# A change to a kernel

A Trainium2 kernel in raw Bass. Each change is traced through the code before it is run; then its result is given, and at the end why.

## The inputs

From the reference program:

~~~python
D_MODEL = 2048
BATCH = 1
SEQ = 256
DEPTH = 2
SB_HEADS = 4
SB_HEAD_DIM = 128
SB_WIDTH = SB_HEADS * SB_HEAD_DIM
Q_BLOCK = 128
SSD_HEADS = 24
SSD_HEAD_DIM = 64
SSD_WIDTH = SSD_HEADS * SSD_HEAD_DIM
SSD_GROUPS = 4
SSD_STATE = 128
SSD_CONV = 4
SSD_CHUNK = 128
SSD_CONV_CH = SSD_WIDTH + 2 * SSD_GROUPS * SSD_STATE
AB_IN = 3 * SB_WIDTH + SSD_WIDTH + SSD_CONV_CH + SSD_HEADS
AB_SPLITS = [SB_WIDTH, 2 * SB_WIDTH, 3 * SB_WIDTH, 3 * SB_WIDTH + SSD_WIDTH, 3 * SB_WIDTH + SSD_WIDTH + SSD_CONV_CH]
AB_OUT = SB_WIDTH + SSD_WIDTH
LRU_WIDTH = 1536
LRU_BLOCK = 128
LRU_BLOCKS = LRU_WIDTH // LRU_BLOCK
LRU_CONV = 4
LRU_C = 8.0
S5_GROUPS = 32
S5_GROUP_CH = 16
S5_WIDTH = S5_GROUPS * S5_GROUP_CH
S5_STATE = 64
S5_CHUNK = 128
CD_IN = 2 * LRU_WIDTH + S5_WIDTH
CD_OUT = LRU_WIDTH + S5_WIDTH
D_FF = 4096
FFN_CONV = 3
EPS = 1e-6
N_EVEN = (DEPTH + 1) // 2
N_ODD = DEPTH // 2
kernel_name = 'hybrid_sb_ssd_rglru_s5_trunk'
~~~

The reference program's inputs, by name, type and shape:

~~~text
x: float32 [1, 256, 2048]
norm_mix: float32 [2, 2048]
norm_ffn: float32 [2, 2048]
norm_final: float32 [2048]
ab_w_in: float32 [1, 2048, 5656]
ab_conv_w: float32 [1, 4, 2560]
ab_conv_b: float32 [1, 2560]
ab_dt_bias: float32 [1, 24]
ab_a_log: float32 [1, 24]
ab_d_skip: float32 [1, 24]
ab_ssd_norm: float32 [1, 1536]
ab_w_out: float32 [1, 2048, 2048]
cd_w_in: float32 [1, 2048, 3584]
cd_conv_w: float32 [1, 4, 1536]
cd_conv_b: float32 [1, 1536]
cd_w_a: float32 [1, 12, 128, 128]
cd_b_a: float32 [1, 1536]
cd_w_i: float32 [1, 12, 128, 128]
cd_b_i: float32 [1, 1536]
cd_lambda: float32 [1, 1536]
cd_log_dt: float32 [1, 32]
cd_a_re: float32 [1, 32, 64]
cd_a_im: float32 [1, 32, 64]
cd_b_re: float32 [1, 32, 64, 16]
cd_b_im: float32 [1, 32, 64, 16]
cd_c_re: float32 [1, 32, 16, 64]
cd_c_im: float32 [1, 32, 16, 64]
cd_d_skip: float32 [1, 512]
cd_w_glu: float32 [1, 512, 512]
cd_b_glu: float32 [1, 512]
cd_w_out: float32 [1, 2048, 2048]
ffn_w_up: float32 [2, 2048, 8192]
ffn_conv_w: float32 [2, 3, 4096]
ffn_conv_b: float32 [2, 4096]
ffn_w_down: float32 [2, 4096, 2048]
~~~

## The kernel

This version passes the check below. Parts that the changes do not touch are left out, as marked.

~~~python
from contextlib import ExitStack
import concourse.bass as bass
from concourse import mybir
ALU = mybir.AluOpType
ACT = mybir.ActivationFunctionType
F32 = mybir.dt.float32
F32R = mybir.dt.float32r
P = 128
TOK = 256
TT = TOK // P
D = 2048
KT = D // P
COLS = 512
FT = COLS // P
HK = 2
RING = 4
EPS = 1e-6
SB_HEADS, SB_DH = 4, 128
SSD_HEADS, SSD_P, SSD_GROUPS, SSD_N, SSD_CONV = 24, 64, 4, 128, 4
SSD_W = SSD_HEADS * SSD_P
XT = SSD_W // P
RH = SSD_HEADS // SSD_GROUPS
LRU_W, LRU_CONV, LRU_C = 1536, 4, 8.0
LT = LRU_W // P
# ... lines 25 to 28 left out
DFF, FFN_CONV = 4096, 3
HT = DFF // P
# ... lines 31 to 43 left out
NPARAM = _at
# ... lines 45 to 67 left out
PER_GROUP = KT // HK
DT_UNITS = 2
CHUNKS = D // COLS
AB_UNITS = sum(DT_UNITS if k == "dt" else PER_GROUP for k, _ in AB_GROUPS)
CD_UNITS = PER_GROUP * len(CD_GROUPS)
CD_STEPS = GATE_AT[-1] + 7
OUT_UNITS = CHUNKS * PER_GROUP
UP_ITERS = DFF // COLS
UP_UNITS = UP_ITERS * 2 * PER_GROUP
DOWN_PER = HT // HK
DOWN_UNITS = CHUNKS * DOWN_PER
U_AB = 0
U_OUT0 = U_AB + AB_UNITS
U_UP0 = U_OUT0 + OUT_UNITS
U_DOWN0 = U_UP0 + UP_UNITS
U_CD = U_DOWN0 + DOWN_UNITS
U_OUT1 = U_CD + CD_UNITS
U_UP1 = U_OUT1 + OUT_UNITS
U_DOWN1 = U_UP1 + UP_UNITS
U_END = U_DOWN1 + DOWN_UNITS
AB_ACCS = sum({"dt": 1, "v": TT}.get(k, FT) for k, _ in AB_GROUPS)
CD_ACCS = FT * len(CD_GROUPS)
OUT_ACCS = CHUNKS * TT
UP_ACCS = UP_ITERS * 2 * FT
A_AB = 0
A_OUT0 = A_AB + AB_ACCS
A_UP0 = A_OUT0 + OUT_ACCS
A_DOWN0 = A_UP0 + UP_ACCS
A_CD = A_DOWN0 + OUT_ACCS
A_OUT1 = A_CD + CD_ACCS
A_UP1 = A_OUT1 + OUT_ACCS
A_DOWN1 = A_UP1 + UP_ACCS
A_END = A_DOWN1 + OUT_ACCS
# ... lines 101 to 103 left out
D_DOWN0 = D_OUT0 + CHUNKS
D_CD = D_DOWN0 + CHUNKS
D_OUT1 = D_CD + (FT - 1) * len(CD_GROUPS)
D_DOWN1 = D_OUT1 + CHUNKS
A_NORM = [0, A_UP0, A_CD, A_UP1, A_END]
H_AB = 0
H_UP0 = H_AB + AB_ACCS - TT
H_CD = H_UP0 + 2 * UP_ITERS
H_UP1 = H_CD + CD_ACCS
GELU_C = 0.7978845608028654
GELU_K = 0.044715
TWO_PI = (6.28125, 0.0019350051879882812, 3.01991598196e-07)
ROUND = 12582912.0
def trunk(nc, t, out):
    def at(name, shape, dtype, offset):
        return nc.alloc_sbuf_tensor_at(name, shape, dtype, offset=offset)
    KB = 1024
    base = 16512
    raw = at("raw", [P, RING, HK * COLS], F32, base)
    w_hi = at("w_hi", [P, RING, HK * COLS], F32R, base + 16 * KB)
    w_lo = at("w_lo", [P, RING, HK * COLS], F32R, base + 32 * KB)
    res = at("res", [P, TT, D], F32, base + 48 * KB)
    y = at("y", [P, KT, 2, TOK], F32R, base + 64 * KB)
    hff = at("hff", [P, HT, 2, TOK], F32R, base + 96 * KB)
    cat = hff
    mix2 = base + 128 * KB
    xn = at("xn", [P, TT, D], F32, mix2)
    c0 = base + 160 * KB
    params = at("params", [P, NPARAM], F32, c0)
    ident = at("ident", [P, P], F32, c0 + 2304)
    ones = at("ones", [P, P], F32, c0 + 2304 + 512)
# ... lines 135 to 141 stand in the diff
    c8 = at("c8", [P, LT], F32, c1 + 384)
    parity = at("parity", [P, 2], F32, c1 + 448)[:, :]
    strips = at("strips", [P, 8], F32, c1 + 480)[:, :]
# ... lines 145 to 149 left out
    tmp = at("tmp", [P, FT, TOK], F32, mix1 + 32 * KB)
# ... lines 151 to 183 left out
    g_fin = at("g_fin", [P, D], F32, mix1)
    with ExitStack() as ctx:
        ps = ctx.enter_context(nc.psum_tensor("ps", [P, 8, COLS], F32))
        def sem(name):
            return ctx.enter_context(nc.semaphore(name))
        raw_loaded = [sem(f"raw_loaded{n}") for n in range(RING)]
        hi_ready, lo_ready, unit_used = sem("hi_ready"), sem("lo_ready"), sem("unit_used")
        acc_done, acc_free, half_copied = sem("acc_done"), sem("acc_free"), sem("half_copied")
        x_loaded, rows_loaded, small_loaded = sem("x_loaded"), sem("rows_loaded"), sem("small_loaded")
# ... lines 193 to 199 stand in the diff
        xtap0, xconv, xact, z_act = sem("xtap0"), sem("xconv"), sem("xact"), sem("z_act")
        dt_abs, dt_exp, dt_w, dt_ln, dt_a, cs_ready = (
            sem("dt_abs"), sem("dt_exp"), sem("dt_w"), sem("dt_ln"), sem("dt_a"), sem("cs_ready"))
        cs_turned, cs_t_ready, x_turned, xdt_ready = (
            sem("cs_turned"), sem("cs_t_ready"), sem("x_turned"), sem("xdt_ready"))
        cb_done, cb_free, cs_spread, decay_ready, decay_cut, m_ready, yh_done, ys_ready = (
            sem("cb_done"), sem("cb_free"), sem("cs_spread"), sem("decay_ready"), sem("decay_cut"),
            sem("m_ready"), sem("yh_done"), sem("ys_ready"))
        sq_ready, sq_summed, gn_ms, gn_sd, gn_rstd = (
            sem("sq_ready"), sem("sq_summed"), sem("gn_ms"), sem("gn_sd"), sem("gn_rstd"))
        o_ready, o_hi, o_lo = sem("o_ready"), sem("o_hi"), sem("o_lo")
        zs_done, ln_ready, sp_ready, sp_cut, zs_full, w_exp, w_cut, att_done = (
            sem("zs_done"), sem("ln_ready"), sem("sp_ready"), sem("sp_cut"),
# ... lines 213 to 227 left out
        gfin_loaded, out_ready, stored = sem("gfin_loaded"), sem("out_ready"), sem("stored")
# ... lines 229 to 238 left out
        def plus(n, it, per):
            return n if it is None else it * per + n
        def flat(b):
            return b[:, :, :].rearrange("p a b -> p (a b)")
        def pcol(name, n):
            return params[:, COL[name] + n:COL[name] + n + 1]
        block = ctx.enter_context(nc.Block())
        @block.sync
        def _(sp):
# ... lines 248 to 267 left out
            def out_proj(u, w, per):
                with sp.Fori(0, CHUNKS) as i:
                    for k in range(per):
                        load(u + k, w[:, HK * k:HK * k + HK, bass.ds(i * COLS, COLS)], i, per)
            def up_proj(u, w):
                with sp.Fori(0, UP_ITERS) as i:
                    for part in range(2):
                        for k in range(PER_GROUP):
                            load(u + part * PER_GROUP + k,
                                 w[:, HK * k:HK * k + HK, bass.ds(i * COLS + (1 - part) * DFF, COLS)],
                                 i, 2 * PER_GROUP)
            x_rows = t["x"][0].rearrange("(tt p) d -> p tt d", p=P)
            for tt in range(TT):
                sp.dma_start(res[:, tt, :], x_rows[:, tt, :]).then_inc(x_loaded, 16)
# ... lines 282 to 285 left out
            in_proj(U_CD, w_cd, CD_GROUPS)
            out_proj(U_OUT1, w_out[1], PER_GROUP)
            up_proj(U_UP1, w_up[1])
            out_proj(U_DOWN1, w_down[1], DOWN_PER)
        @block.tensor
        def _(pe):
            def unit(u, it=None, per=0):
# ... lines 293 to 303 stand in the diff
                        pe.matmul(ps[:, bank0 + f, :], half(w_hi, u)[:, kk, cols],
                                  y[:, kt, :, :].rearrange("p a b -> p (a b)"),
                                  start=kt == 0, stop=False)
                        mm = pe.matmul(ps[:, bank0 + f, 0:TOK], half(w_lo, u)[:, kk, cols], y[:, kt, 0, :],
                                       start=False, stop=kt == KT - 1)
                mm.then_inc(unit_used, 1)
            def tm_unit(u, k, per_acc, lhs, banks, it=None, per=0):
                unit(u, it, per)
                for tt in range(TT):
                    for kk in range(HK):
                        kt = HK * k + kk
                        hi = lhs[:, kt, 0, tt * P:tt * P + P]
                        lo = lhs[:, kt, 1, tt * P:tt * P + P]
                        pe.matmul(banks(tt), hi, half(w_hi, u)[:, kk, :], start=kt == 0, stop=False)
                        pe.matmul(banks(tt), hi, half(w_lo, u)[:, kk, :], start=False, stop=False)
                        mm = pe.matmul(banks(tt), lo, half(w_hi, u)[:, kk, :], start=False,
                                       stop=kt == HK * per_acc - 1)
                    if k == per_acc - 1 and tt < TT - 1:
                        mm.then_inc(acc_done, 1)
                mm.then_inc(unit_used, 1)
            def dt_units(u, a):
                for k in range(DT_UNITS):
                    unit(u + k)
                    if k == 0:
                        pe.wait_ge(acc_free, a - FT + 1)
                    for kk in range(KT // 2):
                        kt = k * KT // 2 + kk
                        w = [parts[:, (u + k) % RING, kk * P:kk * P + P] for parts in (w_hi, w_lo)]
                        pe.matmul(ps[:, a % FT, :], w[0], y[:, kt, :, :].rearrange("p a b -> p (a b)"),
# ... lines 333 to 363 stand in the diff
                for n in range(PT):
                    rows = min(P, NPARAM - n * P)
                    mm = pe.transpose(ps[:, n // 4, (n % 4) * P:(n % 4) * P + rows], prow[0:rows, n, :],
                                      ident[0:rows, 0:rows])
                mm.then_inc(rows_turned, 1)
                pe.wait_ge(params_ready, 1)
            def turn_dt():
                pe.wait_ge(cs_ready, 1)
                for tt in range(TT):
                    pe.transpose(ps[:, 4, tt * 32:tt * 32 + SSD_HEADS], dts[:, tt * P:tt * P + P],
                                 ident[0:SSD_HEADS, 0:SSD_HEADS])
                    mm = pe.transpose(ps[:, 4, 64 + tt * 32:64 + tt * 32 + SSD_HEADS], cs[:, tt * P:tt * P + P],
                                      ident[0:SSD_HEADS, 0:SSD_HEADS])
                mm.then_inc(cs_turned, 1)
            def turn_x(n):
                if n == 0:
                    pe.wait_ge(xact, 5)
                tt, q = n % TT, n // TT
                if n >= 2:
                    pe.wait_ge(xdt_ready, n - 1)
                for j in range(4):
                    mm = pe.transpose(ps[:, 5 + n % 2, j * P:j * P + P],
                                      xbc[:, 4 * q + j, tt * P:tt * P + P], ident[:, :])
                mm.then_inc(x_turned, 1)
            def ssd_spread(n):
# ... lines 389 to 401 left out
                for j in range(2):
                    h = 2 * n + j
                    mm = pe.matmul(ps[:, 5, j * TOK:j * TOK + TOK],
# ... lines 405 to 466 left out
            def mix_ab():
                u, a, m = U_AB, A_AB, 0
                for kind, _ in AB_GROUPS:
                    if kind == "dt":
                        dt_units(u, a)
                        u, a, m = u + DT_UNITS, a + 1, m + DT_UNITS
                        continue
                    if kind == "v":
                        pe.wait_ge(acc_free, a - 2)
                    for k in range(PER_GROUP):
# ... lines 477 to 491 stand in the diff
                        kt = HK * k + kk
                        cols = slice(f * P, f * P + P)
                        pe.matmul(ps[:, bank[f], :], half(w_hi, u)[:, kk, cols],
                                  y[:, kt, :, :].rearrange("p a b -> p (a b)"), start=kt == 0, stop=False)
                        mm = pe.matmul(ps[:, bank[f], 0:TOK], half(w_lo, u)[:, kk, cols], y[:, kt, 0, :],
                                       start=False, stop=kt == KT - 1)
                    if k == PER_GROUP - 1 and f < FT - 1:
                        mm.then_inc(acc_done, 1)
# ... lines 500 to 505 stand in the diff
                                          b_pad[:, ri, 4 * q:4 * q + 4, :, :].rearrange("p a b c -> p (a b c)"),
                                          ident[:, :])
                for ri in range(2):
                    for q in range(UT):
                        mm = pe.transpose(ps[:, 6 + ri, q * P:q * P + P],
                                          c_pad[:, ri, q, :, :].rearrange("p a b -> p (a b)"), ident[:, :])
                mm.then_inc(s5_turned, 1)
# ... lines 513 to 523 left out
            def s5_in(j):
                q, jj = j // 4, j % 4
                rows = slice(32 * jj, 32 * jj + 32)
# ... lines 527 to 531 left out
                for ri in range(2):
                    mm = pe.matmul(ps[:, 6, ri * TOK:ri * TOK + TOK], bb[rows, ri, q, :], ut[rows, q, :],
                                   start=ri == 0, stop=True, skip_group_check=True)
                mm.then_inc(bu_done, 1)
            def s5_out(j):
                q, jj = j // 4, j % 4
                rows = slice(32 * jj, 32 * jj + 32)
# ... lines 539 to 541 left out
                for ri in range(2):
                    mm = pe.matmul(ps[rows, 7, 0:TOK], cc[:, ri, q, rows], st[:, j % 2, ri, :],
                                   start=ri == 0, stop=ri == 1)
                mm.then_inc(y5_done, 1)
            def glu():
                pe.wait_ge(glu_in, 1)
                pe.wait_ge(glu_loaded, 16)
                for f in range(UT):
                    for k in range(UT):
                        mm = pe.matmul(ps[:, 4 + f, 0:TOK], w_glu[:, k, f * P:f * P + P], ut[:, k, :],
# ... lines 552 to 558 stand in the diff
                        s5_out(j)
                    if m == at_:
                        s5_in(j)
                for g, at_ in enumerate(LRU_AT):
                    if m == at_ + 5:
                        gates(g, (0, 1))
# ... lines 565 to 576 stand in the diff
                kt = HK * k + HK
                if kt <= SB_HEADS:
# ... lines 579 to 584 stand in the diff
                    pe.wait_ge(o_lo, XT + kt)
                else:
                    pe.wait_ge(g5_lo, kt - LT)
# ... lines 588 to 605 stand in the diff
            def link(ins):
                chain[0] += 1
                ins.then_inc(a_chain, 1)
                act.wait_ge(a_chain, chain[0])
            def split(u, it=None, per=0):
                if u >= U_END and it is None:
                    return
                act.wait_ge(raw_loaded[u % RING], plus(16 * (u // RING + 1), it, 16 * per // RING))
# ... lines 614 to 627 stand in the diff
                    for k in range(PER_GROUP - 1):
                        split(u + k + RING, i, 2 * PER_GROUP)
                    act.wait_ge(unit_used, i * 2 * PER_GROUP + (u + PER_GROUP))
                    act.activation(tmp[:, :, :], ps[:, 0:FT, TOK:2 * TOK], ACT.Copy).then_inc(half_copied, 1)
                    split(u + PER_GROUP - 1 + RING, i, 2 * PER_GROUP)
                    act.wait_ge(ffn_conv, i + (done + 1))
                    act.activation(cv[:, :, :], cv[:, :, :], ACT.Silu).then_inc(ffn_act, 1)
                    for k in range(PER_GROUP, 2 * PER_GROUP - 1):
                        split(u + k + RING, i, 2 * PER_GROUP)
                    act.wait_ge(unit_used, i * 2 * PER_GROUP + (u + 2 * PER_GROUP))
                    act.activation(ffn_tv[:, :, :], ps[:, FT:2 * FT, TOK:2 * TOK], ACT.Copy).then_inc(half_copied, 1)
                    split(u + 2 * PER_GROUP - 1 + RING, i, 2 * PER_GROUP)
                    act.wait_ge(ffn_h, i + (done + 1))
                    act.activation(hff[:, bass.ds(i * FT, FT), 0, :], ffn_v[:, :, :], ACT.Copy).then_inc(ffn_hi, 1)
# ... lines 642 to 663 stand in the diff
                    dims = " ".join("abc"[:len(src.shape)])
                    flat = src.rearrange(f"{dims} -> ({dims})").rearrange("(r p) -> r p", p=P)
                    act.dma_start(prow[p:p + m, tile, :], flat[r:r + m, :]).then_inc(rows_loaded, 16)
                act.dma_start(tiny[0:SSD_HEADS, 16:17], t["ab_dt_bias"].rearrange("a h -> h a")).then_inc(small_loaded, 16)
                act.dma_start(tiny[0:SSD_HEADS, 17:18], t["ab_a_log"].rearrange("a h -> h a")).then_inc(small_loaded, 16)
# ... lines 669 to 693 left out
            def ab_step(m):
                for g, at_ in enumerate(CONV_AT):
                    if m == at_ + 1:
# ... lines 697 to 699 left out
                        for f in range(FT):
                            n = FT * g + f
                            ins = act.activation(cv[:, f, :], xbc[:, n, :], ACT.Identity, bias=pcol("ab_conv_b", n),
                                                 scale=pcol("ab_conv_w", (SSD_CONV - 1) * 20 + n))
# ... lines 704 to 732 left out
                for q in range(XT // FT):
                    if m == GNORM_AT + 4 + q:
                        for n in range(FT * q, FT * q + FT):
                            act.wait_ge(o_ready, n + 1)
                            act.activation(cat[:, SB_HEADS + n, 0, :], zg[:, n, :], ACT.Copy).then_inc(o_hi, 1)
# ... lines 738 to 743 left out
            def group(kind, u, a, d, step=None):
                per = DT_UNITS if kind == "dt" else PER_GROUP
                for k in range(per):
                    if k == per - 1 and kind != "v":
                        for f in range(1 if kind == "dt" else FT):
                            if kind == "dt" or f == FT - 1:
                                act.wait_ge(unit_used, u + per)
                            else:
                                act.wait_ge(acc_done, d + f + 1)
                            act.activation(tmp[:, (a + f) % FT, :], ps[:, (a + f) % FT, TOK:2 * TOK], ACT.Copy,
                                           scale=SB_DH ** -0.5 if kind == "q" else 1.0).then_inc(half_copied, 1)
                    split(u + k + RING)
                    if step is not None:
                        step(k)
                return u + per, a + {"dt": 1, "v": TT}.get(kind, FT), d + D_OF.get(kind, FT - 1)
            def mix_ab():
                u, a, d, m = U_AB, A_AB, D_AB, 0
                for kind, _ in AB_GROUPS:
                    u, a, d = group(kind, u, a, d, lambda k: ab_step(m + k))
                    m = u - U_AB
                for h in range(SB_HEADS):
                    act.wait_ge(att_done, h + 1)
                    act.activation(cat[:, h, 0, :], ps[:, 4 + h, 0:TOK], ACT.Copy).then_inc(att_hi, 1)
# ... lines 767 to 812 left out
            def cd_step(m):
                for g, at_ in enumerate(LRU_AT):
                    if m == at_ + 2:
# ... lines 816 to 818 left out
                        for f in range(FT):
                            n = FT * g + f
                            ins = act.activation(cv[:, f, :], xin[:, f, :], ACT.Identity, bias=pcol("cd_conv_b", n),
                                                 scale=pcol("cd_conv_w", (LRU_CONV - 1) * LT + n))
# ... lines 823 to 855 left out
            def mix_cd():
# ... lines 857 to 861 left out
                for f in range(UT):
                    act.wait_ge(glu_done, f + 1)
                    act.activation(s5_gate[:, f, :], ps[:, 4 + f, 0:TOK], ACT.Sigmoid,
                                   bias=pcol("cd_b_glu", f)).then_inc(glu_act, 1)
                for f in range(UT):
                    act.wait_ge(g5_ready, f + 1)
                    act.activation(cat[:, LT + f, 0, :], ut[:, f, :], ACT.Copy).then_inc(g5_hi, 1)
            param_loads()
            for n in range(RING):
# ... lines 871 to 896 stand in the diff
            def mark(ins):
                made[0] += 1
                return ins.then_inc(v_chain, 1)
            def join():
                dve.wait_ge(v_chain, made[0] if base_at[0] is None else base_at[0] + made[0])
            def link(ins):
                mark(ins)
                join()
            def split(u, it=None, per=0):
                if u >= U_END and it is None:
                    return
                dve.wait_ge(hi_ready, plus(u + 1, it, per))
                dve.tensor_tensor(w_lo[:, u % RING, :], raw[:, u % RING, :], w_hi[:, u % RING, :],
                                  ALU.subtract).then_inc(lo_ready, 1)
            def out_proj(u, d, per, last=False):
                n = CHUNKS - 1 if last else CHUNKS
                def add(i, cols, banks, done):
                    for tt in range(TT):
                        if tt < TT - 1:
                            dve.wait_ge(acc_done, plus(d + done + 1, i, 1))
                        else:
                            dve.wait_ge(unit_used, plus(u + (done + 1) * per, i, per))
                        r = res[:, tt, cols]
                        dve.tensor_tensor(r, banks(tt), r, ALU.add).then_inc(acc_free, 1)
                with dve.Fori(0, n) as i:
                    for k in range(per - 1):
                        split(u + k + RING, i, per)
                    add(i, bass.ds(i * COLS, COLS), lambda tt: ps[:, bass.ds(i * TT + tt, 1), :], 0)
                    split(u + per - 1 + RING, i, per)
                if last:
                    for k in range(per - RING):
                        split(u + n * per + k + RING)
                    add(None, slice(n * COLS, D), lambda tt: ps[:, n * TT + tt, :], n)
            def up_proj(u, a, h, layer):
                done = UP_ITERS * layer
                per = 2 * PER_GROUP
                chain0 = made[0]
                with dve.Fori(0, UP_ITERS) as i:
                    base_at[0] = i * 2
                    def weight(tap, f):
                        c = COL["ffn_conv_w"] + (layer * FFN_CONV + tap) * HT + f
                        return params[:, bass.ds(i * FT + c, 1)]
                    for k in range(PER_GROUP - 1):
                        split(u + k + RING, i, per)
                    dve.wait_ge(half_copied, i * 2 + (h + 1))
                    for f in range(FT):
                        dve.tensor_tensor(ffn_g[:, f, :], ps[:, f, 0:TOK], tmp[:, f, :], ALU.add).then_inc(acc_free, 1)
                    dve.wait_ge(acc_free, i * 2 * FT + (a + FT))
                    for f in range(FT):
                        bias = params[:, bass.ds(i * FT + (COL["ffn_conv_b"] + layer * HT + f), 1)]
                        ins = dve.tensor_scalar(cv[:, f, :], ffn_g[:, f, :], weight(2, f), bias, ALU.mult, ALU.add)
                    link(ins)
                    for lag in (1, 2):
                        for f in range(FT):
                            c = cv[:, f, lag:TOK]
                            ins = dve.scalar_tensor_tensor(out=c, in0=ffn_g[:, f, 0:TOK - lag], scalar=weight(2 - lag, f),
# ... lines 953 to 960 stand in the diff
                        dve.tensor_tensor(ffn_v[:, f, :], ps[:, FT + f, 0:TOK], ffn_tv[:, f, :], ALU.add
                                          ).then_inc(acc_free, 1)
                    dve.wait_ge(ffn_act, i + (done + 1))
                    dve.wait_ge(acc_free, i * 2 * FT + (a + 2 * FT))
                    dve.tensor_tensor(ffn_v[:, :, :], ffn_v[:, :, :], cv[:, :, :], ALU.mult).then_inc(ffn_h, 1)
                    split(u + per - 1 + RING, i, per)
                    dve.wait_ge(ffn_hi, i + (done + 1))
                    dve.tensor_tensor(hff[:, bass.ds(i * FT, FT), 1, :], ffn_v[:, :, :],
                                      hff[:, bass.ds(i * FT, FT), 0, :], ALU.subtract).then_inc(ffn_lo, 1)
                assert made[0] - chain0 == 2
# ... lines 971 to 998 stand in the diff
                dve.wait_ge(rows_turned, 1)
                dve.tensor_copy(params[:, 0:COLS], ps[:, 0, :])
                dve.tensor_copy(params[:, COLS:NPARAM], ps[:, 1, 0:NPARAM - COLS]).then_inc(params_ready, 1)
                dve.wait_ge(params_ready, 1)
                dve.wait_ge(consts_ready, 5)
                link(dve.reduce_sum(parity, strips.rearrange("p (k g) -> p g k", g=2), axis=mybir.AxisListType.X))
            def group(kind, u, a, d, h, dst, step=None):
                per = DT_UNITS if kind == "dt" else PER_GROUP
                for k in range(per):
                    if k == per - 1:
                        if kind == "v":
                            for tt in range(TT):
                                if tt < TT - 1:
                                    dve.wait_ge(acc_done, d + tt + 1)
                                else:
                                    dve.wait_ge(unit_used, u + per)
                                dve.tensor_copy(dst(tt), ps[:, (a + tt) % FT, :]).then_inc(acc_free, 1)
                        else:
                            for f in range(1 if kind == "dt" else FT):
                                dve.wait_ge(half_copied, h + f + 1)
                                rows = slice(0, SSD_HEADS) if kind == "dt" else slice(0, P)
                                dve.scalar_tensor_tensor(
                                    out=dst(f), in0=ps[rows, (a + f) % FT, 0:TOK],
                                    scalar=SB_DH ** -0.5 if kind == "q" else 1.0, in1=tmp[rows, (a + f) % FT, :],
                                    op0=ALU.mult, op1=ALU.add).then_inc(acc_free, 1)
                    split(u + k + RING)
                    if step is not None:
                        step(k)
                a += {"dt": 1, "v": TT}.get(kind, FT)
                d += D_OF.get(kind, FT - 1)
                h += {"dt": 1, "v": 0}.get(kind, FT)
                dve.wait_ge(acc_free, a)
# ... lines 1031 to 1328 left out
            def s5_skip(q):
                dve.wait_ge(y5_done, 4 * (q + 1))
                dve.scalar_tensor_tensor(out=ut[:, q, :], in0=ut[:, q, :], scalar=pcol("cd_d_skip", q),
                                         in1=ps[:, 7, 0:TOK], op0=ALU.mult, op1=ALU.add).then_inc(y5_ready, 1)
# ... lines 1333 to 1339 stand in the diff
                        s5_states(j)
                    if m == at_ + S5_OUT + 1 and j % 4 == 3:
                        s5_skip(j // 4)
# ... lines 1343 to 1362 left out
            def mix_cd():
                u, a, d, h = U_CD, A_CD, D_CD, H_CD
                for n, (kind, _) in enumerate(CD_GROUPS):
                    dst = ut if kind == "u" else xin
# ... lines 1367 to 1393 left out
            def link(ins):
                mark(ins)
                pool.wait_ge(g_chain, chain[0])
# ... lines 1397 to 1495 left out
~~~

## The check

Each version is built for the chip and then run in the instruction-level simulator with its race detector on. The run must end, and the outputs must be finite and agree with the reference within bounds. A version can fail by a data race, a semaphore race, a deadlock, NaN or inf, wrong values, a read of memory that it has not written, or a refusal by the build. The simulator fills memory that was never written with NaN and refuses most reads of bytes that still belong to an earlier tile. The race detector takes semaphore waits and drains, with what follows from them, as order. Queue order serves between TensorE's matmuls and transposes, except in the row-tile case below; on another engine it does not order a compute instruction's write after an earlier compute instruction's read, whatever the distance. It also counts as data races, when nothing orders them, two engines on one PSUM bank and 32-partition quadrant, reads included; two matmuls from different row tiles of one tiling mode into one bank and quadrant; and two Pool instructions in which different Q7 cores both read or both write the same 16 partitions, the cores being counted from each operand's start partition. A wait on an engine's compute instruction covers its earlier compute instructions. Most reads of SBUF or PSUM bytes last written under another tensor's name are refused, padding included.

## Change 1, to the kernel above

~~~diff
--- before.py
+++ after.py
@@ -135,7 +135,8 @@
     neg_ones = at("neg_ones", [P, P], F32, c0 + 2304 + 1024)
     neg_tri = at("neg_tri", [P, P], F32, c0 + 2304 + 1536)
     s5p = at("s5p", [P, 26, ST], F32, c0 + 4352)
-    tiny = at("tiny", [P, 64], F32, c0 + 6016)
+    tiny = at("tiny", [P, 56], F32, c0 + 6016)
+    ssq = at("ssq", [P, TT, CHUNKS], F32, c0 + 6240)
     c1 = c0 + 6272
     dt_t = at("dt_t", [P, TT, SSD_HEADS], F32, c1)
     cs_t = at("cs_t", [P, TT, SSD_HEADS], F32, c1 + 192)
@@ -193,7 +194,8 @@
         consts_ready, rows_turned, params_ready = sem("consts_ready"), sem("rows_turned"), sem("params_ready")
         v_chain, a_chain, g_chain = sem("v_chain"), sem("a_chain"), sem("g_chain")
         ssq_ready, ms_ready, sd_ready = sem("ssq_ready"), sem("ms_ready"), sem("sd_ready")
-        rstd_ready, xn_ready, turned = sem("rstd_ready"), sem("xn_ready"), sem("turned")
+        rstd_ready, xn0_ready, xn1_ready, turned = (
+            sem("rstd_ready"), sem("xn0_ready"), sem("xn1_ready"), sem("turned"))
         y_hi_ready, y_lo_ready = sem("y_hi_ready"), sem("y_lo_ready")
         ffn_conv, ffn_act, ffn_h, ffn_hi, ffn_lo = (
             sem("ffn_conv"), sem("ffn_act"), sem("ffn_h"), sem("ffn_hi"), sem("ffn_lo"))
@@ -293,11 +295,13 @@
                 pe.wait_ge(lo_ready, plus(u + 1, it, per))
             def half(parts, u):
                 return parts[:, u % RING, :].rearrange("p (k n) -> p k n", k=HK)
-            def fm_unit(u, k, a, bank0, free_lag, it=None, per=0, aper=0):
+            def fm_unit(u, k, a, bank0, free_lag, it, per, aper, n):
                 unit(u, it, per)
                 for f in range(FT):
+                    if bank0 == 0:
+                        y_made(n, k, f)
                     if k == 0:
-                        pe.wait_ge(acc_free, plus(a + f + 1 - free_lag, it, aper)) if a + f + 1 > free_lag else None
+                        pe.wait_ge(acc_free, plus(a + f + 1 - free_lag, it, aper))
                     for kk in range(HK):
                         kt = HK * k + kk
                         cols = slice(f * P, f * P + P)
@@ -333,31 +337,34 @@
                                   start=kt == 0, stop=False)
                         mm = pe.matmul(ps[:, a % FT, 0:TOK], w[1], y[:, kt, 0, :], start=False, stop=kt == KT - 1)
                     mm.then_inc(unit_used, 1)
-            def out_proj(u, a, per, lhs, ready=None):
-                pe.wait_ge(acc_free, a)
+            def out_proj(u, a, per, lhs, ready, free):
+                pe.wait_ge(acc_free, free)
                 with pe.Fori(0, CHUNKS) as i:
                     def banks(tt):
                         return ps[:, bass.ds(i * TT + tt, 1), :]
                     for k in range(per):
-                        if ready is not None:
-                            ready(k)
+                        ready(k)
                         tm_unit(u + k, k, per, lhs, banks, i, per)
-            def up_proj(u, a):
-                pe.wait_ge(acc_free, a)
+            def up_proj(u, a, n):
                 with pe.Fori(0, UP_ITERS) as i:
                     for part in range(2):
                         for k in range(PER_GROUP):
                             fm_unit(u + part * PER_GROUP + k, k, a + part * FT, part * FT, 2 * FT,
-                                    i, 2 * PER_GROUP, 2 * FT)
+                                    i, 2 * PER_GROUP, 2 * FT, n)
             def norm(n):
-                pe.wait_ge(xn_ready, TT * (n + 1))
-                for kt in range(KT):
-                    if kt >= 4:
-                        pe.wait_ge(y_lo_ready, KT * n + kt - 3)
-                    for tt in range(TT):
-                        mm = pe.transpose(ps[:, 4 + kt % 4, tt * P:tt * P + P], xn[:, tt, kt * P:kt * P + P], ident[:, :])
+                for b in range(KT // 2):
+                    if b % 2 == 0:
+                        pe.wait_ge(xn0_ready, CHUNKS * n + b // 2 + 1)
+                        pe.wait_ge(xn1_ready, CHUNKS * n + b // 2 + 1)
+                    for j in range(2):
+                        kt = 2 * b + j
+                        for tt in range(TT):
+                            mm = pe.transpose(ps[:, b, j * TOK + tt * P:j * TOK + tt * P + P],
+                                              xn[:, tt, kt * P:kt * P + P], ident[:, :])
                     mm.then_inc(turned, 1)
-                pe.wait_ge(y_lo_ready, KT * (n + 1))
+            def y_made(n, k, f):
+                if f == 0 or k == 0:
+                    pe.wait_ge(y_lo_ready, KT * n + HK * (f if k == 0 else k) + HK)
             def turn_params():
                 pe.wait_ge(consts_ready, 4)
                 pe.wait_ge(rows_loaded, 16 * len(list(param_pieces())))
@@ -477,15 +484,17 @@
                         if kind == "v":
                             tm_unit(u + k, k, PER_GROUP, y, lambda tt: ps[:, (a + tt) % FT, :])
                         else:
-                            fm_rot(u + k, k, a, [(a + f) % FT for f in range(FT)])
+                            fm_rot(u + k, k, a, [(a + f) % FT for f in range(FT)], 0 if m == 0 else None)
                         ab_step(m + k)
                     u, a, m = u + PER_GROUP, a + (TT if kind == "v" else FT), m + PER_GROUP
                 pe.wait_ge(acc_free, A_OUT0)
                 for h in range(SB_HEADS):
                     attend(h)
-            def fm_rot(u, k, a, bank):
+            def fm_rot(u, k, a, bank, n=None):
                 unit(u)
                 for f in range(FT):
+                    if n is not None:
+                        y_made(n, k, f)
                     if k == 0 and a + f + 1 > FT:
                         pe.wait_ge(acc_free, a + f + 1 - FT)
                     for kk in range(HK):
@@ -500,6 +509,7 @@
                 mm.then_inc(unit_used, 1)
             def s5_turn():
                 pe.wait_ge(s5_pads, 2)
+                pe.wait_ge(y_lo_ready, 3 * KT)
                 for ri in range(2):
                     for q in range(UT):
                         mm = pe.transpose(ps[:, 4 + ri, q * P:q * P + P],
@@ -552,7 +562,7 @@
                                        start=k == 0, stop=k == UT - 1)
                     mm.then_inc(glu_done, 1)
             def cd_step(m):
-                if m == 2:
+                if m == 3:
                     s5_turn()
                 for j, at_ in enumerate(S5_AT):
                     if m == at_ + S5_OUT:
@@ -565,12 +575,11 @@
                     if m == at_ + 6:
                         gates(g, (2, 3))
             def mix_cd():
-                pe.wait_ge(acc_free, A_CD)
                 for n in range(len(CD_GROUPS)):
                     a = A_CD + FT * n
                     for k in range(PER_GROUP):
                         m = PER_GROUP * n + k
-                        fm_rot(U_CD + m, k, a, [(a + f) % FT for f in range(FT)])
+                        fm_rot(U_CD + m, k, a, [(a + f) % FT for f in range(FT)], 2 if n == 0 else None)
                         cd_step(m)
                 glu()
             def ab_ready(k):
@@ -579,6 +588,8 @@
                     pe.wait_ge(att_lo, kt)
                 else:
                     pe.wait_ge(o_lo, kt - SB_HEADS)
+            def ffn_ready(layer, k):
+                pe.wait_ge(ffn_lo, UP_ITERS * layer + HK * k // FT + 1)
             def cd_ready(k):
                 kt = HK * k + HK
                 if kt <= LT:
@@ -588,18 +599,16 @@
             turn_params()
             norm(0)
             mix_ab()
-            out_proj(U_OUT0, A_OUT0, PER_GROUP, cat, ab_ready)
+            out_proj(U_OUT0, A_OUT0, PER_GROUP, cat, ab_ready, A_OUT0)
             norm(1)
-            up_proj(U_UP0, A_UP0)
-            pe.wait_ge(ffn_lo, UP_ITERS)
-            out_proj(U_DOWN0, A_DOWN0, DOWN_PER, hff)
+            up_proj(U_UP0, A_UP0, 1)
+            out_proj(U_DOWN0, A_DOWN0, DOWN_PER, hff, lambda k: ffn_ready(0, k), A_DOWN0 - FT)
             norm(2)
             mix_cd()
-            out_proj(U_OUT1, A_OUT1, PER_GROUP, cat, cd_ready)
+            out_proj(U_OUT1, A_OUT1, PER_GROUP, cat, cd_ready, A_OUT1)
             norm(3)
-            up_proj(U_UP1, A_UP1)
-            pe.wait_ge(ffn_lo, 2 * UP_ITERS)
-            out_proj(U_DOWN1, A_DOWN1, DOWN_PER, hff)
+            up_proj(U_UP1, A_UP1, 3)
+            out_proj(U_DOWN1, A_DOWN1, DOWN_PER, hff, lambda k: ffn_ready(1, k), A_DOWN1 - FT)
         @block.scalar
         def _(act):
             chain = [0]
@@ -614,14 +623,26 @@
                 if u >= RING:
                     act.wait_ge(unit_used, plus(u - RING + 1, it, per))
                 act.activation(w_hi[:, u % RING, :], raw[:, u % RING, :], ACT.Copy).then_inc(hi_ready, 1)
-            def out_proj(u, per, last=False):
+            def squares(i, free, count):
+                if free is not None:
+                    act.wait_ge(acc_free, free)
+                    act.wait_ge(ssq_ready, count)
+                for tt in range(TT):
+                    chunk = slice(i * COLS, (i + 1) * COLS) if isinstance(i, int) else bass.ds(i * COLS, COLS)
+                    column = slice(i, i + 1) if isinstance(i, int) else bass.ds(i, 1)
+                    act.activation(tmp[:, 2 * tt:2 * tt + 2, :].rearrange("p a b -> p (a b)"), res[:, tt, chunk],
+                                   ACT.Square, accum_out=ssq[:, tt, column]).then_inc(ssq_ready, 1)
+            def out_proj(u, a, per, n_norm, last=False):
                 n = CHUNKS - 1 if last else CHUNKS
+                count = TT * CHUNKS * n_norm
                 with act.Fori(0, n) as i:
                     for k in range(per):
                         split(u + k + RING, i, per)
+                    squares(i, i * TT + (a + TT), i * TT + count)
                 if last:
                     for k in range(per - RING):
                         split(u + n * per + k + RING)
+                    squares(n, a + CHUNKS * TT, count + TT * n)
             def up_proj(u, a, layer):
                 done = UP_ITERS * layer
                 with act.Fori(0, UP_ITERS) as i:
@@ -642,22 +663,33 @@
             def norm(n):
                 if n == 0:
                     act.wait_ge(x_loaded, 32)
-                else:
-                    act.wait_ge(acc_free, A_NORM[n])
-                act.activation(xn[:, 0, :], res[:, 0, :], ACT.Square, accum_out=tiny[:, 0:1]).then_inc(ssq_ready, 1)
+                    for i in range(CHUNKS):
+                        if i:
+                            act.wait_ge(ssq_ready, TT * i)
+                        squares(i, None, None)
                 act.wait_ge(ms_ready, n + 1)
                 act.activation(tiny[:, 4:6], tiny[:, 2:4], ACT.Sqrt).then_inc(sd_ready, 1)
                 act.wait_ge(rstd_ready, n + 1)
-                act.activation(xn[:, 0, :], res[:, 0, :], ACT.Copy, scale=tiny[:, 6:7]).then_inc(xn_ready, 1)
                 if n == 4:
                     return
+                def scale(c):
+                    cols = slice(c * COLS, (c + 1) * COLS)
+                    act.activation(xn[:, 0, cols], res[:, 0, cols], ACT.Copy, scale=tiny[:, 6:7]).then_inc(xn0_ready, 1)
+                def highs(b):
+                    act.wait_ge(turned, KT // 2 * n + b + 1)
+                    name = ("norm_mix", "norm_ffn")[n % 2]
+                    for j in range(2):
+                        kt = 2 * b + j
+                        act.activation(y[:, kt, 0, :], ps[:, b, j * TOK:(j + 1) * TOK], ACT.Copy,
+                                       scale=pcol(name, KT * (n // 2) + kt)).then_inc(y_hi_ready, 1)
                 if n == 0:
                     act.wait_ge(params_ready, 1)
-                name = ("norm_mix", "norm_ffn")[n % 2]
-                for kt in range(KT):
-                    act.wait_ge(turned, KT * n + kt + 1)
-                    act.activation(y[:, kt, 0, :], ps[:, 4 + kt % 4, 0:TOK], ACT.Copy,
-                                   scale=pcol(name, KT * (n // 2) + kt)).then_inc(y_hi_ready, 1)
+                scale(0)
+                for c in range(CHUNKS):
+                    if c + 1 < CHUNKS:
+                        scale(c + 1)
+                    highs(2 * c)
+                    highs(2 * c + 1)
             def param_loads():
                 for name, r, tile, p, m in param_pieces():
                     src = t[name]
@@ -871,26 +903,27 @@
                 split(n)
             norm(0)
             mix_ab()
-            out_proj(U_OUT0, PER_GROUP)
+            out_proj(U_OUT0, A_OUT0, PER_GROUP, 1)
             norm(1)
             bc_loads()
             load_gate_weights(0)
             up_proj(U_UP0, A_UP0, 0)
-            out_proj(U_DOWN0, DOWN_PER)
+            out_proj(U_DOWN0, A_DOWN0, DOWN_PER, 2)
             norm(2)
             mix_cd()
-            out_proj(U_OUT1, PER_GROUP)
+            out_proj(U_OUT1, A_OUT1, PER_GROUP, 3)
             norm(3)
             up_proj(U_UP1, A_UP1, 1)
-            out_proj(U_DOWN1, DOWN_PER, last=True)
-            act.wait_ge(acc_free, A_END)
+            out_proj(U_DOWN1, A_DOWN1, DOWN_PER, 4, last=True)
             act.dma_start(g_fin[:, :], t["norm_final"].rearrange("(a d) -> a d", a=1).broadcast_to([P, D])
                           ).then_inc(gfin_loaded, 16)
             norm(4)
             for tt in range(TT):
-                act.wait_ge(out_ready, tt + 1)
-                act.dma_start(out[0, tt * P:tt * P + P, :], xn[:, tt, :]).then_inc(stored, 16)
-            act.wait_ge(stored, 16 * TT)
+                for c in range(CHUNKS):
+                    act.wait_ge(out_ready, CHUNKS * tt + c + 1)
+                    act.dma_start(out[0, tt * P:tt * P + P, c * COLS:(c + 1) * COLS],
+                                  xn[:, tt, c * COLS:(c + 1) * COLS]).then_inc(stored, 16)
+            act.wait_ge(stored, 16 * TT * CHUNKS)
         @block.vector
         def _(dve):
             made, base_at = [0], [None]
@@ -953,8 +986,9 @@
                                                            in1=c, op0=ALU.mult, op1=ALU.add)
                         if lag == 1:
                             link(ins)
+                            split(u + PER_GROUP - 1 + RING, i, per)
                     ins.then_inc(ffn_conv, 1)
-                    for k in range(PER_GROUP - 1, per - 1):
+                    for k in range(PER_GROUP, per - 1):
                         split(u + k + RING, i, per)
                     dve.wait_ge(half_copied, i * 2 + (h + 2))
                     for f in range(FT):
@@ -971,28 +1005,27 @@
                 made[0] = chain0 + 2 * UP_ITERS
                 base_at[0] = None
             def norm(n):
-                if n == 0:
-                    dve.wait_ge(x_loaded, 32)
-                else:
-                    dve.wait_ge(acc_free, A_NORM[n])
-                link(dve.tensor_tensor_reduce(xn[:, 1, :], res[:, 1, :], res[:, 1, :], 1.0, 0.0, ALU.mult, ALU.add,
-                                              accum_out=tiny[:, 1:2]))
-                dve.wait_ge(ssq_ready, n + 1)
+                dve.wait_ge(ssq_ready, TT * CHUNKS * (n + 1))
+                link(dve.reduce_sum(tiny[:, 0:2], ssq[:, :, :], axis=mybir.AxisListType.X))
                 dve.tensor_scalar(tiny[:, 2:4], tiny[:, 0:2], 1.0 / D, EPS, ALU.mult, ALU.add).then_inc(ms_ready, 1)
                 dve.wait_ge(sd_ready, n + 1)
                 dve.reciprocal(tiny[:, 6:8], tiny[:, 4:6]).then_inc(rstd_ready, 1)
                 dve.wait_ge(rstd_ready, n + 1)
-                dve.tensor_scalar(xn[:, 1, :], res[:, 1, :], tiny[:, 7:8], None, ALU.mult).then_inc(xn_ready, 1)
                 if n == 4:
-                    dve.wait_ge(xn_ready, TT * 5)
                     dve.wait_ge(gfin_loaded, 16)
                     for tt in range(TT):
-                        dve.tensor_tensor(xn[:, tt, :], xn[:, tt, :], g_fin[:, :], ALU.mult).then_inc(out_ready, 1)
+                        for c in range(CHUNKS):
+                            cols = slice(c * COLS, (c + 1) * COLS)
+                            dve.scalar_tensor_tensor(out=xn[:, tt, cols], in0=res[:, tt, cols], scalar=tiny[:, 6 + tt:7 + tt],
+                                                     in1=g_fin[:, cols], op0=ALU.mult, op1=ALU.mult).then_inc(out_ready, 1)
                     return
+                for c in range(CHUNKS):
+                    cols = slice(c * COLS, (c + 1) * COLS)
+                    dve.tensor_scalar(xn[:, 1, cols], res[:, 1, cols], tiny[:, 7:8], None, ALU.mult).then_inc(xn1_ready, 1)
                 name = ("norm_mix", "norm_ffn")[n % 2]
                 for kt in range(KT):
                     dve.wait_ge(y_hi_ready, KT * n + kt + 1)
-                    dve.scalar_tensor_tensor(out=y[:, kt, 1, :], in0=ps[:, 4 + kt % 4, 0:TOK],
+                    dve.scalar_tensor_tensor(out=y[:, kt, 1, :], in0=ps[:, kt // 2, kt % 2 * TOK:(kt % 2 + 1) * TOK],
                                              scalar=pcol(name, KT * (n // 2) + kt), in1=y[:, kt, 0, :],
                                              op0=ALU.mult, op1=ALU.subtract).then_inc(y_lo_ready, 1)
             def param_columns():
@@ -1333,7 +1366,7 @@
             def cd_step(m):
                 if m == 0:
                     s5_inputs()
-                if m == 3:
+                if m == 4:
                     s5_matrices()
                 for j, at_ in enumerate(S5_AT):
                     if m == at_ + 1:
~~~

### Trace

1. Hunks in order.
   - `tiny` shrinks to 56 columns and `ssq` is added at c0+6240.
   - `xn_ready` splits into `xn0_ready` and `xn1_ready`.
   - PE `fm_unit` gains `y_made`, and its `acc_free` wait becomes unconditional.
   - PE `out_proj` takes `ready` and `free`; `up_proj` loses its entry wait.
   - PE `norm` uses banks 0 to 7, two kt per bank, and drops its closing `y_lo_ready` wait.
   - `fm_rot` gets `y_made`; `s5_turn` gets a `y_lo_ready` wait and moves to m=3; `s5_matrices` moves to m=4.
   - `ffn_ready` is added.
   - ACT gets `squares` writing `tmp` and `ssq`, and a new `norm` with `scale` and `highs`. The store is cut into chunks.
   - DVE moves one split, reduces `ssq`, scales `xn` by chunk and reads PSUM at `kt // 2`.

2. Space. `tiny` takes 56·4 = 224 bytes, c0+6016 to c0+6240. `ssq` takes 2·4·4 = 32 bytes, ending at c0+6272, which is c1. The fit is exact. Printed uses of `tiny` stay below column 18; uses in the omitted lines cannot be seen.

3. Are all `ssq` columns written before the read? Norm 0 runs `squares(i, None, None)` for i = 0..3 with two increments each, giving 8. DVE waits `TT * CHUNKS * (n + 1)` = 8. For norm 1, ACT's `out_proj` adds 8 more, to 16, and DVE waits 16. The last call runs Fori for i = 0..2, then `squares(n, a + CHUNKS * TT, count + TT * n)` with n = 3, giving 40 for norm 4, which waits 8·5 = 40. The counts agree.

4. Does `squares` read `res` after the adds? In trip i it waits `acc_free` at a+2i+2, so both adds of chunk i are done. Trip 0 gives a+2 and trip 3 gives a+8. Its scratch `tmp` is rewritten each trip. `ssq_ready` at count+2i covers ACT's own earlier `squares` writes, and DVE's projection reads of `tmp` precede the `acc_free` values waited for. `ssq` is rewritten only after ACT waited on `rstd_ready`, which follows DVE's `reduce_sum`. These orders close.

5. Can the new ACT wait on DVE form a cycle? ACT issues all `per` splits of trip i before waiting. DVE's add comes after `per - 1` splits, whose `hi_ready` is supplied. PE's units of chunk i are already split. Then DVE adds and ACT goes on. For the final chunk ACT issues the remaining `per - RING` splits and then waits. There is no cycle.

6. `reduce_sum(tiny[:, 0:2], ssq[:, :, :], axis=X)` takes [P,2,4] to [P,2], all in SBUF. `link` covers the following read. Rewrites of `tiny[:, 2:8]` follow the `sd_ready` and `rstd_ready` waits of the previous norm, and ACT's later `ssq_ready` covers its earlier reads. Shapes and order hold.

7. PE `norm`, n = 0: b = 0 waits for `xn0_ready` 1 and `xn1_ready` 1; b = 2 for 2; b = 6 for 4. ACT's four `scale` calls and DVE's four `tensor_scalar` calls supply them. `turned` rises by 8 per norm, and `highs(b)` waits `8 * n + b + 1`. Are banks 0 to 7 free? The `xn` chunks depend on every `ssq` increment and therefore on every `acc_free` of the preceding projection. For n = 0, PE's wait on `params_ready` closes banks 0 and 1.

8. The evacuation of one bank, b = 0, n = 0. ACT waits `turned` ≥ 1, then runs two activations with no wait between them. For j = 0, `ps[:, b, j * TOK:(j + 1) * TOK]` reads bank 0 columns 0:256 and `y_hi_ready` becomes 1. For j = 1 it reads bank 0 columns 256:512 and `y_hi_ready` becomes 2.

9. DVE at kt = 0 waits `y_hi_ready` at `KT * n + kt + 1` = 1, then reads `ps[:, kt // 2, kt % 2 * TOK:(kt % 2 + 1) * TOK]`, which is bank 0 columns 0:256. Is that read ordered with ACT's j = 1 read of bank 0? DVE's wait of 1 is met by ACT's j = 0 instruction and covers nothing later. ACT waits for no `y_lo_ready` in `highs`; its next wait is `turned`. PE's `norm` no longer waits for `y_lo_ready` either, so `turned` brings no such order.

10. Both reads span 128 partitions, so all four quadrants of bank 0 are shared. The columns are disjoint, but the Trainium skill's PSUM page says that two engines on one bank and quadrant collide whatever the bytes, two reads included. The check counts the same pair as a race. The pair is unordered and starts off the same event, so on an ordinary schedule ACT reads the second half while DVE reads the first.

11. A middle trip, b = 3, kt = 6: DVE waits 7, ACT reads kt = 7 in bank 3, with no order. The last, b = 7, kt = 14: ACT's kt = 15 read against DVE's kt = 14 read in bank 7. Every bank of every norm repeats it. In the removed code `4 + kt % 4` put kt and kt+1 in different banks; a bank came round again only at kt+4, and PE's `y_lo_ready` wait of `KT * n + kt - 3` before that transpose ordered ACT's reuse after DVE's read.

12. Do PE's first projections collide with the evacuation? `y_made` at k = 0 waits `KT * n + 2f + 2`, which is DVE's second read of bank f, so f = 0 waits 2 and f = 3 waits 8. Later k waits 2k+2 and k = 7 waits 16, before part 1 touches banks 4 to 7. `s5_turn` waits for 3·KT before banks 4 to 7. These close. The omitted list of groups leaves unseen whether the m = 0 group is one that reaches `fm_rot`.

13. DOWN: `A_DOWN0 - FT` leaves banks 4 to 7 possibly being read, but chunk 0 uses banks 0 and 1. Its `ffn_ready` at k = 15 waits 30//4+1 = 8, the last `ffn_lo`, before chunk 2 reaches bank 4. The split moved in DVE's `up_proj` waits for a `hi_ready` that ACT issues before its `ffn_conv` wait. Neither fails.

14. Forecast: the ACT and DVE reads of one PSUM bank in `norm`, unordered from the first norm on, are met first and should be reported as a bank conflict. No deadlock or value fault precedes them in the printed lines.

Verdict before the run: it fails with a data race (chance of passing: 4 in 100).

### Result

The version failed with a data race.

~~~text
PsumBankConflict: PSUM bank conflict (core 0): DVE READ(ps) and the earlier Activation READ(ps) both use PSUM bank 0, partitions 0-31, and nothing orders them: the earlier instruction is Activation instruction #43 and engine DVE is only synchronized with Activation instructions through #42.
Prior Instruction I-5917 : ACT Activation out=[dt.float32r@y_53_set+512:[[8192, 128], [1, 256]]] in=[dt.float32@ps_set+256:[[4096, 128], [1, 256]], 0, dt.float32@params_56_set+1:[[568, 128], [1, 1]], 0] func=ActivationFunctionType.Copy  update:S[y_hi_ready]++1
Current Instruction I-7835 : DVE TensorScalarPtr wait:S[y_hi_ready]>=1 out=[dt.float32r@y_53_set+256:[[8192, 128], [1, 256]]] in=[dt.float32@ps_set:[[4096, 128], [1, 256]], dt.float32@params_56_set:[[568, 128], [1, 1]], dt.float32r@y_53_set:[[8192, 128], [1, 256]]] op0=AluOpType.mult reverse0=False op1=AluOpType.subtract reverse1=False apply_transpose=False is_tensor_scalar_addr=False is_scalar_tensor_tensor=True is_tensor_tensor_scan=False negate_second_output=False  update:S[y_lo_ready]++1
~~~

## Trying a fix

Steps 9 and 10 found this fault. In the message, Activation instruction #43 is the kt = 1 read at ps+256, while DVE's kt = 0 read waits `y_hi_ready` >= 1, which covers only #42. DVE must wait for both ACT reads of its bank.

~~~diff
--- before.py
+++ after.py
@@ -1025,5 +1025,5 @@
                 name = ("norm_mix", "norm_ffn")[n % 2]
                 for kt in range(KT):
-                    dve.wait_ge(y_hi_ready, KT * n + kt + 1)
+                    dve.wait_ge(y_hi_ready, KT * n + kt // 2 * 2 + 2)
                     dve.scalar_tensor_tensor(out=y[:, kt, 1, :], in0=ps[:, kt // 2, kt % 2 * TOK:(kt % 2 + 1) * TOK],
                                              scalar=pcol(name, KT * (n // 2) + kt), in1=y[:, kt, 0, :],
~~~

For kt = 0 and 1 DVE now waits 2, and for 14 and 15 it waits 16, so both ACT reads of a bank precede both DVE reads. ACT never waits for DVE inside `highs`, hence no cycle, and the last count equals the increments supplied. `y_made` still follows DVE's second read. No space is added. What remains is a fault in left-out lines, such as the AB group order or the moved S5 steps. Chance of passing: 84 in 100.

The patched version failed with a data race.

~~~text
PsumBankConflict: PSUM bank conflict (core 0): PE WRITE(ps) and the earlier DVE READ(ps) both use PSUM bank 3, partitions 0-31, and nothing orders them: the earlier instruction is DVE instruction #836 and engine PE is only synchronized with DVE instructions through #830. Two engines may not access one 2048-byte PSUM bank within the same 32-partition quadrant at the same time, reads included and whether or not their bytes overlap (here partitions 0-127 on DVE and 0-127 on PE): the bank is one single-ported RAM per partition and the hardware does not arbitrate. On trn2 the NEFF runs to completion and NRT reports TRAINIUM_NC_ERROR_TYPE_PSUM_COLLISION (NRT_EXEC_COMPLETED_WITH_ERR, code 1004), a colliding read can return corrupted data and a colliding Activation or DVE write is mostly dropped; measured for every pairing of a PE write, an Activation read or write and a DVE read or write in one block, clean across quadrants and across banks. Order the two with a semaphore wait, or put them on different banks. (neuron-cc's scheduler fences such pairs, in a pass concourse does not run; Tile s
~~~

### A second try, on top of the first

The first fault is gone; one it hid now shows. The message, cut before its instruction lines, reports a PE write to bank 3 against DVE's read #836, with PE ordered only through #830. The given widths make `AB_ACCS` likely 43 (8 for q and k, 2 for v, 32 for eight more groups, 1 for dt). Adding 8, 64 and 8 gives `A_CD` = 123. Then 123 % 4 = 3, so `mix_cd`'s first `fm_rot` unit begins in bank 3. The change's `y_made(2, 0, 0)` waits only 34, DVE's kt = 1, while bank 3's second read is kt = 7, six instructions later: 830 and 836 fit. At k = 0 the wait must use the bank, not f. Later k keep the operand count. `fm_unit` uses bank f where it calls `y_made`.

~~~diff
--- before.py
+++ after.py
@@ -300,5 +300,5 @@
                 for f in range(FT):
                     if bank0 == 0:
-                        y_made(n, k, f)
+                        y_made(n, k, f, f)
                     if k == 0:
                         pe.wait_ge(acc_free, plus(a + f + 1 - free_lag, it, aper))
@@ -363,7 +363,7 @@
                                               xn[:, tt, kt * P:kt * P + P], ident[:, :])
                     mm.then_inc(turned, 1)
-            def y_made(n, k, f):
+            def y_made(n, k, f, bank):
                 if f == 0 or k == 0:
-                    pe.wait_ge(y_lo_ready, KT * n + HK * (f if k == 0 else k) + HK)
+                    pe.wait_ge(y_lo_ready, KT * n + HK * (bank if k == 0 else k) + HK)
             def turn_params():
                 pe.wait_ge(consts_ready, 4)
@@ -495,5 +495,5 @@
                 for f in range(FT):
                     if n is not None:
-                        y_made(n, k, f)
+                        y_made(n, k, f, bank[f])
                     if k == 0 and a + f + 1 > FT:
                         pe.wait_ge(acc_free, a + f + 1 - FT)
~~~

`mix_cd`'s first unit should now wait for 40, 34, 36 and 38, each at least the second DVE read of banks 3, 0, 1 and 2. The smallest wait still covers kt 0 and 1, the operands of k = 0. DVE's norm needs nothing from these units, so no cycle arises, and the final count stays 48. The run already passed norms 0 and 1. The remaining risk is the moved `s5_turn` and `s5_matrices` against left-out lines. Chance of passing: 85 in 100.

The patched version passed the check.

The last run passed, so the patch cures the second fault and the first repair holds; the patched version was not run on a chip. DVE gives up starting on a bank's first half while ACT reads the second. In `mix_cd` f = 0 waits for six more reads. The first try's "`y_made` still follows DVE's second read" was false there. The 43 in the second cause was inferred from widths, since `AB_GROUPS` is left out.

## Why change 1 failed

The deciding rule comes from the check and the Trainium skill's PSUM page: two engines on one bank and 32-partition quadrant conflict, two reads with disjoint columns included. Before the change, `4 + kt % 4` put neighbouring kt in different banks, and PE's `y_lo_ready` wait of `KT * n + kt - 3` guarded a bank's return.

The second fault falls under the same rule, with a PE write against a DVE read. A wait that guards a bank must count that bank's last read. In `fm_rot` the bank is `(a + f) % FT`, which need not equal f. The closing wait `pe.wait_ge(y_lo_ready, KT * (n + 1))`, which the change removed, had covered every bank before any projection.

A chip is exposed too: the page reports ScalarE and VectorE reads of one bank and quadrant raising `PSUM_COLLISION`, colliding readers mostly getting wrong data. This kernel on a chip was not run.

The trace in hindsight. The forecast was right about the first fault. Steps 8 to 10 decided it.

Step 12 is false where it says that the `y_made` wait is "DVE's second read of bank f". That holds where the bank is f, but in `mix_cd` the first unit starts in another bank. The trace closed this second race, and the first try's run, with the first fault gone, reported it. The patched version passes the bank to `y_made`.

Step 11 says too much with "every norm": norm 4 returns before it reads any PSUM bank, so only norms 0 to 3 repeat the fault.

Step 12's remark on the m = 0 group rests on left-out lines.

To carry over. When a change packs two evacuated tiles into one PSUM bank, check that each engine's accesses to the bank are ordered, one way or the other, against all of the other engine's accesses in the same quadrants, not just against those of the same columns. When a wait guards a bank's reuse, count it from the bank that the code computes, not from the loop index.
